# A change to a kernel

A Trainium2 kernel in raw Bass for eight cores. Each change is traced through the code before it is run; then its result is given, and at the end why.

## The inputs

From the reference program:

~~~python
D_MODEL = 1024
BATCH = 16
SEQ = 2048
DEPTH = 1
HEAD_DIM = 64
HEADS_PER_GROUP = 8
DILATED_GROUPS = ((128, 1), (512, 4), (2048, 16))
N_ATTN_HEADS = HEADS_PER_GROUP * len(DILATED_GROUPS)
ATTN_QKV_WIDTH = N_ATTN_HEADS * HEAD_DIM
ATTN_OUT_WIDTH = HEADS_PER_GROUP * HEAD_DIM
N_FOURIER_GROUPS = 4
FOURIER_GROUP_DIM = 128
FOURIER_WIDTH = N_FOURIER_GROUPS * FOURIER_GROUP_DIM
D_FF = 4 * D_MODEL
NUM_BUCKETS = 32
REL_MAX_DISTANCE = 1024
Q_OFF = 0
K_OFF = Q_OFF + ATTN_QKV_WIDTH
V_OFF = K_OFF + ATTN_QKV_WIDTH
F_OFF = V_OFF + ATTN_QKV_WIDTH
GA_OFF = F_OFF + FOURIER_WIDTH
GF_OFF = GA_OFF + D_MODEL
IN_WIDTH = GF_OFF + D_MODEL
DEEPNORM_ALPHA = (2 * DEPTH) ** 0.25
DEEPNORM_BETA = (8 * DEPTH) ** -0.25
LN_EPS = 1e-5
NEG_INF = -1e30
def setup_inputs(seed: int = 0) -> dict:
    key = jax.random.key(seed)
    ks = jax.random.split(key, 16)
    f32 = jnp.float32
    nrm = lambda k, shape, scale: jax.random.normal(k, shape, f32) * scale
    return {
        "x": nrm(ks[0], (BATCH, SEQ, D_MODEL), 1.0),
        "rel_bias": nrm(ks[1], (NUM_BUCKETS, N_ATTN_HEADS), 0.1),
        "w_in": nrm(ks[2], (DEPTH, D_MODEL, IN_WIDTH), D_MODEL ** -0.5),
        "w_fourier_out": nrm(ks[3], (DEPTH, FOURIER_WIDTH, D_MODEL), DEEPNORM_BETA * FOURIER_WIDTH ** -0.5),
        "w_attn_out": nrm(ks[4], (DEPTH, ATTN_OUT_WIDTH, D_MODEL), DEEPNORM_BETA * ATTN_OUT_WIDTH ** -0.5),
        "w_out": nrm(ks[5], (DEPTH, D_MODEL, D_MODEL), DEEPNORM_BETA * D_MODEL ** -0.5),
        "ln1_g": 1.0 + nrm(ks[6], (DEPTH, D_MODEL), 0.02),
        "ln1_b": nrm(ks[7], (DEPTH, D_MODEL), 0.02),
        "w_up": nrm(ks[8], (DEPTH, D_MODEL, D_FF), D_MODEL ** -0.5),
        "b_up": nrm(ks[9], (DEPTH, D_FF), 0.02),
        "w_down": nrm(ks[10], (DEPTH, D_FF, D_MODEL), DEEPNORM_BETA * D_FF ** -0.5),
        "b_down": nrm(ks[11], (DEPTH, D_MODEL), 0.02),
        "ln2_g": 1.0 + nrm(ks[12], (DEPTH, D_MODEL), 0.02),
        "ln2_b": nrm(ks[13], (DEPTH, D_MODEL), 0.02),
    }
~~~

## The kernel

This version passes the check below. Parts that the changes do not touch are left out, as marked.

~~~python
import numpy as np
import ml_dtypes
import concourse.bass as bass
import concourse.mybir as mybir
from concourse.bass_utils import run_bass_kernel_spmd
F32 = mybir.dt.float32
BF16 = mybir.dt.bfloat16
AF = mybir.ActivationFunctionType
ALU = mybir.AluOpType
NCORES = 8
S = 2048
D = 1024
NSEQ = 2
DFF = 4096
ALPHA = 2.0 ** 0.25
EPS = 1e-5
NEG = -30000.0
GROUPS = ((128, 1), (512, 4), (2048, 16))
POOL_BYTES = 206 * 1024
TABW = 16 * 512 + 8 * 128
class Res:
    __slots__ = ("name", "writers", "readers", "inherit", "excl")
    def __init__(self, name, inherit=(), excl=False):
        self.name = name
        self.excl = excl
        self.writers = []
        self.readers = []
        self.inherit = list(inherit)
class Op:
    __slots__ = ("eng", "fn", "deps", "dma", "sem", "val", "signal", "idx")
class KB:
    ENGS = ("pe", "act", "dve", "pool", "sp")
    def __init__(self, nc):
        self.nc = nc
        self.ops = {e: [] for e in self.ENGS}
        self.n = 0
        self.ndma = 0
        self.NDMASEM = 16
        self.nsw = 0
        self.dma_last = [None] * self.NDMASEM
        self.dma_cnt = [0] * self.NDMASEM
        self.out_dmas = []
    def op(self, eng, fn, reads=(), writes=(), dma=False, is_out=False):
        o = Op()
        o.eng, o.fn, o.dma, o.signal, o.idx = eng, fn, dma, False, self.n
        self.n += 1
        deps = []
        for r in reads:
            deps += r.inherit
            deps += r.writers
            if r.excl:
                deps += [q for q in r.readers if q.eng != eng]
        for r in writes:
            deps += r.inherit
            deps += r.writers
            deps += r.readers
        if dma and eng == "pool":
            o.sem, o.val = ("sw", self.nsw), 16
            self.nsw += 1
            o.signal = True
        elif dma:
            j = self.ndma % self.NDMASEM
            self.ndma += 1
            if self.dma_last[j] is not None:
                deps.append(self.dma_last[j])
            self.dma_cnt[j] += 1
            o.sem, o.val = j, 16 * self.dma_cnt[j]
            self.dma_last[j] = o
            o.signal = True
        else:
            o.sem, o.val = None, None
        seen = set()
        o.deps = []
        for d in deps:
            if d.idx in seen or d is o:
                continue
            seen.add(d.idx)
            if d.eng == "pe" and eng == "pe" and not d.dma:
                continue
            o.deps.append(d)
            d.signal = True
        for r in reads:
            r.readers.append(o)
        for r in writes:
            r.writers = [o]
            r.readers = []
            r.inherit = []
        self.ops[eng].append(o)
        if is_out:
            self.out_dmas.append(o)
        return o
    def emit(self):
        nc = self.nc
        esem = {e: nc.alloc_semaphore("s_" + e) for e in self.ENGS}
        dsem = {j: nc.alloc_semaphore("d_%d" % j) for j in range(self.NDMASEM)}
        for j in range(self.nsw):
            dsem[("sw", j)] = nc.alloc_semaphore("w_%d" % j)
# ... lines 98 to 106 left out
        def run(e, eng):
            waited = {}
            for o in self.ops[e]:
                for d in o.deps:
                    if d.dma:
                        key, sem, val = ("d", d.sem), dsem[d.sem], d.val
                    else:
                        key, sem, val = ("e", d.eng), esem[d.eng], d.val
                    if waited.get(key, 0) >= val:
# ... lines 116 to 128 left out
            def _(eng):
                run("sp", eng)
            @block.scalar
            def _(eng):
                run("act", eng)
            @block.vector
            def _(eng):
                run("dve", eng)
            @block.gpsimd
            def _(eng):
                run("pool", eng)
            @block.tensor
            def _(eng):
                run("pe", eng)
class Mem:
    def __init__(self, nc):
        self.pool = nc.alloc_sbuf_tensor("pool", [128, POOL_BYTES // 4], F32)
        self.regions = []
        self.top = 0
        self.htop = POOL_BYTES
        self.marks = []
    def mark(self):
        self.marks.append((self.top, len(self.regions)))
    def release(self):
        top, n = self.marks.pop()
        for i in range(n, len(self.regions)):
            self.regions[i][3] = False
        self.top = top
    def alloc(self, name, nbytes, nres=1, high=False):
        nbytes = (nbytes + 31) // 32 * 32
        if high:
            self.htop -= nbytes
            start = self.htop
        else:
            start = self.top
            self.top += nbytes
        assert self.top <= self.htop, (name, self.top, self.htop, nbytes)
        inherit = []
        for (s, e, rs, alive) in self.regions:
            if (not alive) and s < start + nbytes and start < e:
                for r in rs:
                    inherit += r.writers + r.readers + r.inherit
        rs = [Res("%s_%d" % (name, i), inherit) for i in range(nres)]
        self.regions.append([start, start + nbytes, rs, True])
        return start, rs
    def reuse(self, name, start, nbytes, nres=1):
        inherit = []
        for reg in self.regions:
            if reg[0] < start + nbytes and start < reg[1]:
                reg[3] = False
                for r in reg[2]:
                    inherit += r.writers + r.readers + r.inherit
        rs = [Res("%s_%d" % (name, i), inherit) for i in range(nres)]
        self.regions.append([start, start + nbytes, rs, True])
        return rs
    def add_late(self, ops, start, end):
        for (s, e, rs, alive) in self.regions:
            if alive and s < end and start < e:
                for r in rs:
                    r.inherit += ops
    def view(self, off, dtype, shape, parts=128, p0=0):
        n = 1
        for s_ in shape:
            n *= s_
        assert off % 4 == 0
        if dtype == F32:
            ap = self.pool[p0:p0 + parts, off // 4: off // 4 + n]
        else:
            assert n % 2 == 0
            ap = self.pool[p0:p0 + parts, off // 4: off // 4 + n // 2].bitcast(BF16)
        if len(shape) == 1:
            return ap
        names = ["a%d" % i for i in range(len(shape))]
        pat = "p (%s) -> p %s" % (" ".join(names), " ".join(names))
        kw = {names[i]: shape[i] for i in range(1, len(shape))}
        return ap.rearrange(pat, **kw)
def t5_buckets(rel):
    half = 16
    ret = np.where(rel > 0, half, 0)
    n = np.abs(rel)
    max_exact = half // 2
    n_f = np.maximum(n, 1).astype(np.float32)
    large = max_exact + (np.log(n_f / max_exact) / np.log(1024 / max_exact) * (half - max_exact)).astype(np.int32)
    large = np.minimum(large, half - 1)
    return (ret + np.where(n < max_exact, n, large)).astype(np.int32)
def build(debug=None, nseq=NSEQ):
    nc = bass.Bass("TRN2", target_bir_lowering=False)
    kb = KB(nc)
    mem = Mem(nc)
    def din(name, shape, dt=F32):
        return nc.dram_tensor(name, list(shape), dt, kind="ExternalInput").ap()
    x_d = din("x", [NSEQ, S, D])
    wqk_d = din("wqk", [12, 2, 128, 8, 128])
    wv_d = din("wv", [3, 128, 8, 512])
    wf_d = din("wf", [128, 8, 512])
    wg_d = din("wg", [16, 128, 8, 128])
    wao_d = din("wao", [128, 4, D])
# ... lines 226 to 238 left out
    out_d = nc.dram_tensor("out", [NSEQ, S, D], F32, kind="ExternalOutput").ap()
    dbg_d = None
    if debug is not None:
        dbg_d = nc.dram_tensor("dbg", list(debug[1]), debug[2], kind="ExternalOutput").ap()
    banks = [nc.alloc_psum_tensor("bank%d" % i, [128, 512], F32) for i in range(8)]
    bres = [Res("bank%d" % i, excl=True) for i in range(8)]
    bank_free = list(range(8))
    def next_bank():
        i = bank_free.pop(0)
        return banks[i], bres[i]
    def bfree(br):
        i = bres.index(br)
        assert i not in bank_free
        bank_free.append(i)
    def palloc(name, dtype, shape, parts=128, nres=1, high=False):
        n = 1
        for s_ in shape:
            n *= s_
        off, rs = mem.alloc(name, n * (4 if dtype == F32 else 2), nres, high)
        return mem.view(off, dtype, shape, parts), rs, off
    identf, identf_r, _ = palloc("identf", F32, [128])
    identb, identb_r, _ = palloc("identb", BF16, [128])
    onesf, onesf_r, _ = palloc("onesf", F32, [64])
    ccsc, ccsc_r, _ = palloc("ccsc", BF16, [256])
    pvec, pvec_r, _ = palloc("pvec", F32, [72])
    g2b, g2b_r, _ = palloc("g2b", F32, [D])
    b2b, b2b_r, _ = palloc("b2b", F32, [D])
    mhalf, mhalf_r, _ = palloc("mhalf", F32, [8])
    def dma(eng, out, in_, reads=(), writes=(), is_out=False):
        return kb.op(eng, lambda e: e.dma_start(out=out, in_=in_), reads, writes, dma=True, is_out=is_out)
    dma("sp", identf, identf_d, writes=identf_r)
    dma("sp", identb, identb_d, writes=identb_r)
# ... lines 271 to 280 left out
    def evac_copy(out, in_, reads, writes, scale=None, eng=None):
        if eng is None:
            eng = ("act", "dve")[evac_rr[0] % 2]
            evac_rr[0] += 1
        if eng == "act":
            if scale is None:
                return kb.op("act", lambda e: e.activation(out=out, in_=in_, func=AF.Copy), reads, writes)
            return kb.op("act", lambda e: e.activation(out=out, in_=in_, func=AF.Copy, scale=scale), reads, writes)
        if scale is None:
            return kb.op("dve", lambda e: e.tensor_copy(out=out, in_=in_), reads, writes)
        return kb.op("dve", lambda e: e.tensor_scalar(out=out, in0=in_, scalar1=scale, scalar2=None, op0=ALU.mult),
                     reads, writes)
    def mm(out, lhsT, rhs, start, stop, reads, writes, skip=False):
        if skip:
            return kb.op("pe", lambda e: e.matmul(out, lhsT, rhs, start=start, stop=stop, skip_group_check=True),
                         reads, writes)
        return kb.op("pe", lambda e: e.matmul(out, lhsT, rhs, start=start, stop=stop), reads, writes)
    def tr(out, in_, reads, writes):
        return kb.op("pe", lambda e: e.transpose(out, in_, identf), list(reads) + identf_r, writes)
    class Ring:
        def __init__(self, n, nbuf, load):
            self.n, self.nbuf, self.load, self.nxt = n, nbuf, load, 0
        def need(self, k):
            lim = min(self.n - 1, k + self.nbuf - 1)
            while self.nxt <= lim:
                self.load(self.nxt, self.nxt % self.nbuf)
                self.nxt += 1
    wout_s = nc.dram_tensor("wout_s", [128, 8 * D], BF16).ap()
    wup_s = nc.dram_tensor("wup_s", [8, 128, 8 * 512], BF16).ap()
    wdn_s = nc.dram_tensor("wdn_s", [8, 128, 32 * 128], BF16).ap()
    wout_sr = [Res("wout_s")]
    wup_sr = [Res("wup_s%d" % i) for i in range(8)]
    wdn_sr = [Res("wdn_s%d" % i) for i in range(8)]
    cast_jobs = [(wup_s[i], wup_d[i].rearrange("p c n -> p (c n)"), [wup_sr[i]]) for i in range(8)]
    cast_jobs.insert(2, (wout_s, wout_d.rearrange("p c n -> p (c n)"), wout_sr))
    cast_jobs += [(wdn_s[i], wdn_d[i].rearrange("p c n -> p (c n)"), [wdn_sr[i]]) for i in range(8)]
    def emit_scratch_casts(n):
        for _ in range(n):
            if cast_jobs:
                o_, i_, r_ = cast_jobs.pop(0)
                dma("pool", o_, i_, writes=r_)
    den_s = nc.dram_tensor("den_s", [1, 2 * S], F32).ap()
    rden_s = nc.dram_tensor("rden_s", [1, 2 * S], F32).ap()
    den_sr = [Res("den_s")]
    rden_sr = [Res("rden_s")]
    class _Stop(Exception):
        pass
    def finish_debug(ap, rs):
        dma("sp", dbg_d, ap, reads=rs, is_out=True)
        raise _Stop()
    late_stores = []
    try:
        for s in range(nseq):
            mem.mark()
            mem.mark()
            xT, xT_r, _ = palloc("xT", BF16, [8, S], nres=16)
            attnT, attnT_r, _ = palloc("attnT", BF16, [4, S], nres=4)
            xs, xs_r, _ = palloc("xs", F32, [3, D], nres=3, high=True)
            xs_ring = Ring(16, 3, lambda k, b: dma("sp", xs[:, b, :], x_d[s, k * 128:(k + 1) * 128, :],
                                                   writes=[xs_r[b]]))
            xs_ring.need(0)
            if late_stores:
                n0 = kb.n
                for fn_ in late_stores[0]:
                    fn_()
                late_ops = [o for o in kb.ops["sp"] if o.idx >= n0]
                mem.add_late(late_ops, late_stores[1], late_stores[2])
                late_stores.clear()
            mem.mark()
            wv, wv_r, wv_off = palloc("wv", BF16, [2, 8, 512], nres=2)
            wf = mem.view(wv_off, BF16, [8, 512])
            wf_r = []
            mem.mark()
            tab, tab_r, _ = palloc("tab", BF16, [TABW])
            V, V_r, _ = palloc("V", BF16, [3, 16, 8, 65], nres=3)
            Vm = V.rearrange("p g c h e -> p (g c h) e")[:, :, 64:65]
            kb.op("dve", (lambda Vm: lambda e: e.memset(Vm, 1.0))(Vm), writes=V_r)
            wqk, wqk_r, _ = palloc("wqk", BF16, [2, 2, 8, 128], nres=2)
            pair_order = [4 * g + pp for pp in range(4) for g in range(3)]
            def load_wqk(k, b):
                dma("pool", wqk[:, b], wqk_d[pair_order[k]].rearrange("a p c n -> p a c n"), writes=[wqk_r[b]])
            wqk_ring = Ring(12, 2, load_wqk)
            wv_ring = Ring(3, 2, lambda k, b: dma("pool", wv[:, b], wv_d[k], writes=[wv_r[b]]))
            dma("pool", wv[:, 0], wv_d[0], writes=[wv_r[0]])
            wv_ring.nxt = 1
            dma("pool", wqk[:, 0], wqk_d[pair_order[0]].rearrange("a p c n -> p a c n"), writes=[wqk_r[0]])
            wqk_ring.nxt = 1
            dma("pool", tab, tab_d, writes=tab_r)
            wv_ring.need(0)
            wqk_ring.need(0)
            late = []
            def v_chunk(g, d, nkc, c):
                for _ in v_chunk_steps(g, d, nkc, c, None):
                    pass
            def v_chunk_steps(g, d, nkc, c, eng):
                seg, kc = c // nkc, c % nkc
                t0 = (128 * kc) * d + seg
                bk, br = next_bank()
                for dc in range(8):
                    if d == 1:
                        lhsT = xT[:, dc, t0:t0 + 128]
                    else:
                        lhsT = xT[:, dc, t0:t0 + 127 * d + 1:d]
                    mm(bk[:, :], lhsT, wv[:, g % 2, dc, :], dc == 0, dc == 7, xT_r + [wv_r[g % 2]], [br])
                    if dc == 7:
                        def ev(bk=bk, br=br):
                            evac_copy(V[:, g, c, :, 0:64], bk[:, :].rearrange("p (h e) -> p h e", h=8), [br],
                                      [V_r[g]], eng=eng)
                            bfree(br)
                        if eng is None:
                            ev()
                        else:
                            late.append(ev)
                    yield
            for tt in range(16):
                xs_ring.need(tt)
                b = tt % 3
                for half in range(2):
                    bk, br = next_bank()
                    for j in range(4):
                        dc = half * 4 + j
                        tr(bk[:, j * 128:(j + 1) * 128], xs[:, b, dc * 128:(dc + 1) * 128], [xs_r[b]], [br])
                    evac_copy(xT[:, half * 4:half * 4 + 4, tt * 128:(tt + 1) * 128],
                              bk[:, :].rearrange("p (j t) -> p j t", j=4), [br], [xT_r[tt]])
                    bfree(br)
                if tt >= 1:
                    v_chunk(0, 1, 16, tt - 1)
            v_chunk(0, 1, 16, 15)
            if debug is not None and debug[0] == "xT" and s == 0:
                finish_debug(xT, xT_r)
            kb.op("act", lambda e: e.activation(out=tab, in_=tab, func=AF.Exp), tab_r, tab_r)
            for reg in mem.regions:
                if reg[0] >= mem.htop:
                    reg[3] = False
            mem.htop = POOL_BYTES
            acc, acc_r, _ = palloc("acc", F32, [2, S], parts=65, nres=2)
            qk, qk_r, _ = palloc("qk", BF16, [2, 2, S], nres=4)
            PT, PT_r, _ = palloc("PT", BF16, [4, 512], nres=4)
            rd, rd_r, _ = palloc("rd", F32, [32])
            rbc, rbc_r, _ = palloc("rbc", F32, [2, S], parts=64)
            def norm_dma():
                dma("sp", den_s, acc[64:65, :, :].rearrange("o e t -> o (e t)"), reads=acc_r, writes=den_sr)
                dma("sp", rd, den_s.rearrange("o (p j) -> (o p) j", j=32), reads=den_sr, writes=rd_r)
                kb.op("dve", lambda e: e.reciprocal(out=rd, in_=rd), rd_r, rd_r)
                dma("sp", rden_s.rearrange("o (p j) -> (o p) j", j=32), rd, reads=rd_r, writes=rden_sr)
                dma("sp", rbc.rearrange("p e t -> p (e t)"), rden_s.to_broadcast([64, 2 * S]), reads=rden_sr, writes=rbc_r)
            def norm_mul(pp_):
                for e2 in range(2):
                    for tq in range(4):
                        cs = slice(tq * 512, (tq + 1) * 512)
                        kb.op("dve", (lambda cs, e2: lambda e: e.tensor_tensor(
                            out=attnT[64 * e2:64 * e2 + 64, pp_, cs], in0=acc[0:64, e2, cs], in1=rbc[:, e2, cs],
                            op=ALU.mult))(cs, e2), [acc_r[e2]] + rbc_r, [attnT_r[pp_]])
            pt_cnt = [0]
            pending_norm = None
            pairs = [(pp, g) for pp in range(4) for g in range(3)]
            def proj_steps(k, eng=None):
                d = GROUPS[pairs[k][1]][1]
                wb = k % 2
                wqk_ring.need(k)
                for which in range(2):
                    for tq in range(4):
                        bk, br = next_bank()
                        for dc in range(8):
                            mm(bk[:, :], wqk[:, wb, which, dc, :], xT[:, dc, tq * 512:(tq + 1) * 512],
                               dc == 0, dc == 7, xT_r + [wqk_r[wb]], [br])
                            if dc == 7:
                                dst = qk[:, wb, which, :].rearrange("p (r l) -> p r l", r=d)[
                                    :, :, tq * 512 // d:(tq + 1) * 512 // d]
                                src = bk[:, :].rearrange("p (m r) -> p r m", r=d)
                                def ev(dst=dst, src=src, bk=bk, br=br, which=which):
                                    evac_copy(dst, src, [br], [qk_r[wb * 2 + which]],
                                              scale=(0.125 if which == 0 else None), eng=eng)
                                    bfree(br)
                                if eng is None:
                                    ev()
                                else:
                                    late.append(ev)
                            yield
            def v_steps(g, eng=None):
                d = GROUPS[g][1]
                wv_ring.need(g)
                for c in range(16):
                    for _ in v_chunk_steps(g, d, S // d // 128, c, eng):
                        yield
            def dense_for(k):
                if k < 2:
                    for _ in v_steps(k + 1, "act"):
                        yield
                if k + 1 < len(pairs):
                    for _ in proj_steps(k + 1, "act"):
                        yield
            NDENSE = [192, 192] + [64] * 9 + [0]
            for _ in proj_steps(0):
                pass
            for pair_i, (pp, g) in enumerate(pairs):
                if True:
                    win, d = GROUPS[g]
                    L = S // d
                    nkc = L // 128
                    wb = pair_i % 2
                    def make_head(e2, g=g, d=d, L=L, nkc=nkc, pp=pp, wb=wb):
                        hg = 2 * pp + e2
                        h = 8 * g + hg
                        b0 = 64 * e2
                        qT = qk[b0:b0 + 64, wb, 0, :]
                        kT = qk[b0:b0 + 64, wb, 1, :]
                        qkres = [qk_r[wb * 2], qk_r[wb * 2 + 1]]
                        visits = []
                        for c in range(16):
# ... lines 491 to 493 left out
                            if d == 16:
                                bank_i, bcol = c // 4, 128 * (c % 4)
                            else:
                                bank_i, bcol = c // 2, 256 * (c % 2) + j0
                            visits.append((c, seg * L + qa, qb - qa, j0, bank_i, bcol))
# ... lines 499 to 501 left out
                        def emit_qk(bi):
                            bk, br = next_bank()
                            sbanks[bi] = (bk, br)
                            first = True
                            for (c, q0, w, j0, bank_i, bcol) in visits:
                                if bank_i != bi:
                                    continue
                                mm(bk[:, bcol:bcol + w], kT[:, c * 128:(c + 1) * 128], qT[:, q0:q0 + w],
                                   first, False, qkres, [br], skip=True)
                                first = False
                        def emit_exp(bi, pb):
                            bk, br = sbanks.pop(bi)
                            vs = [v for v in visits if v[4] == bi]
                            c0 = min(v[5] for v in vs)
                            c1 = max(v[5] + v[2] for v in vs)
                            kb.op("act", lambda e: e.activation(out=PT[:, pb, c0:c1], in_=bk[:, c0:c1], func=AF.Exp),
                                  [br], [PT_r[pb]])
                            bfree(br)
                            if d == 16:
                                pv = PT[:, pb, :].rearrange("p (a b) -> p a b", a=4)
                                tcols = tab[:, 8192 + 128 * hg:8192 + 128 * hg + 128].unsqueeze(1).to_broadcast(
                                    [128, 4, 128])
                            else:
                                pv = PT[:, pb, c0:c1]
                                tcols = tab[:, 512 * h + c0:512 * h + c1]
                            kb.op("dve", lambda e: e.tensor_tensor(out=pv, in0=pv, in1=tcols, op=ALU.mult),
                                  [PT_r[pb]] + tab_r, [PT_r[pb]])
                        def emit_pv(bi, pb, pend):
                            vs = [v for v in visits if v[4] == bi]
                            for (c, q0, w, j0, bank_i, bcol) in vs:
                                pos = q0
                                while pos < q0 + w:
                                    ot = pos // 512
                                    end = min(q0 + w, (ot + 1) * 512)
                                    if ot not in otile:
                                        otile[ot] = next_bank() + (True,)
                                    ob, obr, first = otile[ot]
                                    otile[ot] = (ob, obr, False)
                                    mm(ob[0:65, pos - ot * 512:end - ot * 512], V[:, g, c, hg, :],
                                       PT[:, pb, bcol + pos - q0:bcol + end - q0],
                                       first, False, [V_r[g], PT_r[pb]], [obr], skip=True)
                                    pos = end
                            nxt = [v for v in visits if v[4] > bi]
                            lim = nxt[0][1] if nxt else S
                            for ot in sorted(otile):
                                if (ot + 1) * 512 <= lim:
                                    ob, obr, _f = otile.pop(ot)
                                    def merge(ot=ot, ob=ob, obr=obr):
                                        if g == 0:
                                            av = acc[:, e2, ot * 512:(ot + 1) * 512]
                                            kb.op("dve", lambda e: e.tensor_copy(out=av, in_=ob[0:65, :]),
                                                  [obr], [acc_r[e2]])
                                        elif g == 1:
                                            av = acc[:, e2, ot:S:4]
                                            kb.op("dve", lambda e: e.tensor_tensor(out=av, in0=ob[0:65, :], in1=av, op=ALU.add),
                                                  [obr, acc_r[e2]], [acc_r[e2]])
                                        else:
                                            av = acc[:, e2, :].rearrange("p (n r) -> p r n", r=16)[:, 4 * ot:4 * ot + 4, :]
                                            src = ob[0:65, :].rearrange("p (j n) -> p j n", j=4)
                                            kb.op("dve", lambda e: e.tensor_tensor(out=av, in0=src, in1=av, op=ALU.add),
                                                  [obr, acc_r[e2]], [acc_r[e2]])
                                        bfree(obr)
                                    pend.append(merge)
                            if not nxt:
                                assert not otile
                        return nb, emit_qk, emit_exp, emit_pv
                    heads = [make_head(0), make_head(1)]
                    items = [(hd, bi) for hd in heads for bi in range(hd[0])]
                    LA = 2
                    for it in items[:LA]:
                        it[0][1](it[1])
                    dense = dense_for(pair_i)
                    per = NDENSE[pair_i] // len(items)
                    if pair_i >= 1:
                        emit_scratch_casts(1)
                    if pending_norm is not None:
                        norm_mul(pending_norm)
                        pending_norm = None
                    pend = []
                    last = None
                    for ii, it in enumerate(items):
                        pb = pt_cnt[0] % 4
                        pt_cnt[0] += 1
                        it[0][2](it[1], pb)
                        for fn in late:
                            fn()
                        late.clear()
                        for mfn in pend:
                            mfn()
                        pend = []
                        if ii + LA < len(items):
                            nx = items[ii + LA]
                            nx[0][1](nx[1])
                        for _ in range(per):
                            next(dense, None)
                        if last is not None:
                            last[0][0][3](last[0][1], last[1], pend)
                        last = (it, pb)
                    for _ in dense:
                        pass
                    for fn in late:
                        fn()
                    late.clear()
                    last[0][0][3](last[0][1], last[1], pend)
                    for mfn in pend:
                        mfn()
                    if pair_i == 1:
                        wf_r.extend(mem.reuse("wf", wv_off, 8 * 512 * 2))
                        dma("pool", wf, wf_d, writes=wf_r)
                if g == 2:
                    norm_dma()
                    pending_norm = pp
            norm_mul(pending_norm)
            emit_scratch_casts(2)
            mem.release()
            if debug is not None and debug[0] == "attnT" and s == 0:
                finish_debug(attnT, attnT_r)
            reft, reft_r, _ = palloc("reft", BF16, [4, S], nres=4)
            wao, wao_r, _ = palloc("wao", BF16, [4, D])
            wfo, wfo_r, _ = palloc("wfo", BF16, [4, D])
            dma("pool", wao, wao_d, writes=wao_r)
            dma("pool", wfo, wfo_d, writes=wfo_r)
            mem.mark()
            UT, UT_r, _ = palloc("UT", BF16, [4, S], nres=16)
            UTe, UTe_r, _ = palloc("UTe", BF16, [4, S // 2])
            UTo, UTo_r, _ = palloc("UTo", BF16, [4, S // 2])
            AB, AB_r, _ = palloc("AB", BF16, [8, 4, 256], nres=1)
            a1024, a1024_r, _ = palloc("a1024", BF16, [4, 128], parts=1)
            c1024, c1024_r, _ = palloc("c1024", BF16, [S], parts=1)
            dftb, dftb_r, _ = palloc("dftb", BF16, [2, 8, 512], nres=2)
            dma("sp", c1024, c1024_d, writes=c1024_r)
            dft_ring = Ring(8, 2, lambda k, b: dma("sp", dftb[:, b], dft_d[k // 2, k % 2], writes=[dftb_r[b]]))
            dft_ring.need(0)
            for gq in range(4):
                for tq in range(4):
                    bk, br = next_bank()
                    for dc in range(8):
                        mm(bk[:, :], wf[:, dc, gq * 128:(gq + 1) * 128], xT[:, dc, tq * 512:(tq + 1) * 512],
                           dc == 0, dc == 7, xT_r + wf_r, [br])
                    evac_copy(UT[:, gq, tq * 512:(tq + 1) * 512], bk[:, :], [br], [UT_r[gq * 4 + tq]], eng="act")
                    bfree(br)
            H = S // 2
            kb.op("dve", lambda e: e.tensor_tensor(out=UTe[:, :, 1:H], in0=UT[:, :, 1:H], in1=UT[:, :, S - 1:H:-1],
                                                   op=ALU.add), UT_r, UTe_r)
            kb.op("dve", lambda e: e.tensor_copy(out=UTe[:, :, 0:1], in_=UT[:, :, 0:1]), UT_r, UTe_r)
            kb.op("dve", lambda e: e.tensor_tensor(out=UTo[:, :, 1:H], in0=UT[:, :, 1:H], in1=UT[:, :, S - 1:H:-1],
                                                   op=ALU.subtract), UT_r, UTo_r)
            kb.op("dve", lambda e: e.memset(UTo[:, :, 0:1], 0.0), (), UTo_r)
            bk, br = next_bank()
            for gq in range(4):
                mm(bk[0:1, gq * 128:(gq + 1) * 128], UT[:, gq, H:H + 1], ccsc[:, 0:128], True, True,
                   UT_r + ccsc_r, [br], skip=True)
            evac_copy(a1024, bk[0:1, :].rearrange("p (g n) -> p g n", g=4), [br], a1024_r, eng="act")
            bfree(br)
            for c in range(8):
                for gp in range(2):
                    bk, br = next_bank()
                    for j in range(2):
                        gq = gp * 2 + j
                        mm(bk[:, j * 256:j * 256 + 128], UTe[:, gq, c * 128:(c + 1) * 128], ccsc[:, 0:128], True, True,
                           UTe_r + ccsc_r, [br], skip=True)
                        mm(bk[:, j * 256 + 128:(j + 1) * 256], UTo[:, gq, c * 128:(c + 1) * 128], ccsc[:, 128:256],
                           True, True, UTo_r + ccsc_r, [br], skip=True)
                    evac_copy(AB[:, c, gp * 2:gp * 2 + 2, :], bk[:, :].rearrange("p (j n) -> p j n", j=2), [br], AB_r)
                    bfree(br)
            li = 0
            for kt in range(4):
                fb = [next_bank() for _ in range(4)]
                for cs_ in range(2):
# ... lines 671 to 673 left out
                    for c in range(8):
                        for gq in range(4):
                            mm(fb[gq][0][:, :], AB[:, c, gq, cs_ * 128:(cs_ + 1) * 128], dftb[:, b, c, :],
                               cs_ == 0 and c == 0, False, AB_r + [dftb_r[b]], [fb[gq][1]])
                for gq in range(4):
                    mm(fb[gq][0][:, :], a1024[0:1, gq, :], c1024[0:1, kt * 512:(kt + 1) * 512], False, True,
                       a1024_r + c1024_r, [fb[gq][1]])
                for gq in range(4):
                    evac_copy(reft[:, gq, kt * 512:(kt + 1) * 512], fb[gq][0][:, :], [fb[gq][1]], [reft_r[gq]])
                    bfree(fb[gq][1])
            mem.release()
            emit_scratch_casts(20)
            if debug is not None and debug[0] == "reft" and s == 0:
                finish_debug(reft, reft_r)
            mergedT, mergedT_r, mergedT_off = palloc("mergedT", BF16, [8, S], nres=8, high=True)
            wout, wout_r, _ = palloc("wout", BF16, [8, D], high=True)
            wup, wup_r, _ = palloc("wup", BF16, [2, 8, 512], nres=2, high=True)
            dma("sp", wout, wout_s, reads=wout_sr, writes=wout_r)
            wup_ring = Ring(32, 2, lambda k, b: dma("sp", wup[:, b], wup_s[k % 8], reads=[wup_sr[k % 8]],
                                                    writes=[wup_r[b]]))
            wup_ring.need(0)
            mem.mark()
            wg, wg_r, _ = palloc("wg", BF16, [4, 8, 128], nres=4)
            gts, gts_r, _ = palloc("gts", BF16, [2, 2, 512], nres=4)
# ... lines 698 to 701 left out
            for dc in range(8):
                wg_ring.need(dc)
                wslots = [2 * (dc % 2), 2 * (dc % 2) + 1]
                for tq in range(4):
# ... lines 706 to 732 left out
                    kb.op("dve", (lambda gbuf, dc, cs: lambda e: e.tensor_tensor(
                        out=mergedT[:, dc, cs], in0=t12[:, gbuf, 0, :], in1=t12[:, gbuf, 1, :], op=ALU.add))(gbuf, dc, cs),
                        [t12_r[gbuf * 2], t12_r[gbuf * 2 + 1]], [mergedT_r[dc]])
            mem.release()
            mem.release()
            mem.release()
            if debug is not None and debug[0] == "mergedT" and s == 0:
                finish_debug(mergedT, mergedT_r)
            mem.mark()
            xr, xr_r, _ = palloc("xr", F32, [3, D], nres=3)
            z1, z1_r, _ = palloc("z1", F32, [2, D], nres=2)
# ... lines 744 to 798 left out
            def ln1_tr(tq, sub, zb):
                ab = tq % 2
                for half in range(2):
# ... lines 802 to 805 left out
                    for j in range(4):
                        dc = half * 4 + j
                        for (dst, dst_r, so, bo) in ((h1T[:, dc, sub * 128:(sub + 1) * 128], h1T_r[dc], G1, B1),
                                                     (ah1T[:, ab, dc, sub * 128:(sub + 1) * 128], ah1T_r[ab * 8 + dc], AG1, AB1)):
                            if half == 0:
                                kb.op("act", (lambda bk, j, dc, dst, so, bo: lambda e: e.activation(
# ... lines 812 to 814 left out
                                    [br] + pvec_r, [dst_r])
                            else:
                                kb.op("dve", (lambda bk, j, dc, dst, so, bo: lambda e: e.tensor_scalar(
                                    out=dst, in0=bk[:, j * 128:(j + 1) * 128],
# ... lines 819 to 822 left out
            def ln2(tq):
                for sub in range(4):
                    ln2_sub(tq, sub)
            def ln2_sub(tq, sub):
                ab = tq % 2
                if True:
                    tt = tq * 4 + sub
                    tok = slice(tt * 128, (tt + 1) * 128)
# ... lines 831 to 859 left out
                    kb.op("pool", lambda e: e.tensor_tensor(
                        out=zn2[:, zb, 512:1024], in0=zn2[:, zb, 512:1024], in1=b2b[:, 512:1024], op=ALU.add),
                        [zn2_r[zb]] + b2b_r, [zn2_r[zb]])
                    stores.append((lambda dst, srcap, rs: lambda: dma("sp", dst, srcap, reads=rs, is_out=True))(
                        out_d[s, tok, :], zn2[:, zb, :], [zn2_r[zb]]))
            def up_fg(tq, fg):
# ... lines 866 to 881 left out
            def down_dc(tq, dc):
                ab = tq % 2
                k = tq * 8 + dc
                wdn_ring.need(k)
                db = k % 2
                bk, br = next_bank()
                for fc in range(32):
                    mm(bk[:, :], wdn[:, db, fc, :], hidT[:, fc, :], fc == 0, fc == 31, hidT_r + [wdn_r[db]], [br])
                kb.op("dve", (lambda bk, dc, ab: lambda e: e.scalar_tensor_tensor(
                    out=ah1T[:, ab, dc, :], in0=bk[:, :], scalar=pvec[:, BDN + dc:BDN + dc + 1], in1=ah1T[:, ab, dc, :],
                    op0=ALU.add, op1=ALU.add))(bk, dc, ab), [br, ah1T_r[ab * 8 + dc]] + pvec_r, [ah1T_r[ab * 8 + dc]])
                bfree(br)
            pend = None
            for sub in range(4):
                zb = ln1_mix(0, sub)
                if pend is not None:
                    ln1_tr(0, pend[0], pend[1])
                pend = (sub, zb)
            ln1_tr(0, pend[0], pend[1])
            if debug is not None and debug[0] == "h1T":
                finish_debug(h1T, h1T_r)
            for tq in range(4):
                for fg in range(8):
                    up_fg(tq, fg)
                    if tq > 0 and 2 <= fg < 6:
                        stores.pop(0)()
                    if tq > 0 and fg < 4:
                        ln2_sub(tq - 1, fg)
                zbs = {}
# ... lines 911 to 921 left out
            if s + 1 < nseq:
                late_stores.extend([list(stores), zn2_off, zn2_off + 3 * D * 4])
                stores = []
            while stores:
                stores.pop(0)()
            mem.release()
            mem.release()
            for reg in mem.regions:
                if reg[0] >= mem.htop:
                    reg[3] = False
            mem.htop = POOL_BYTES
    except _Stop:
        pass
    kb.emit()
    return nc
def host_inputs(x, rel_bias, w_in, w_fourier_out, w_attn_out, w_out, ln1_g, ln1_b, w_up, b_up, w_down, b_down,
# ... lines 938 to 940 left out
    Q, K_, V_, F_, GA, GF = 0, 1536, 3072, 4608, 5120, 6144
    def tile_w(w):
        return np.ascontiguousarray(w.reshape(8, 128, -1).transpose(1, 0, 2))
    wqk = np.stack([np.stack([tile_w(w_in[:, Q + 128 * p:Q + 128 * (p + 1)]),
                              tile_w(w_in[:, K_ + 128 * p:K_ + 128 * (p + 1)])]) for p in range(12)])
    wv = np.stack([tile_w(w_in[:, V_ + 512 * g:V_ + 512 * (g + 1)]) for g in range(3)])
    wf = tile_w(w_in[:, F_:F_ + 512])
    wg = np.stack([tile_w(w_in[:, GA + 128 * i:GA + 128 * (i + 1)]) for i in range(16)])
    wao = np.ascontiguousarray(np.asarray(w_attn_out, f32)[0].reshape(4, 128, D).transpose(1, 0, 2))
# ... lines 950 to 962 left out
    for g, (win, d) in enumerate(GROUPS):
        bk = t5_buckets(rel * d)
        for hh in range(8):
# ... lines 966 to 969 left out
            else:
                tab[:, 512 * h:512 * h + 512] = np.tile(t_, (1, 2))
# ... lines 972 to 981 left out
    identb = np.eye(128).astype(ml_dtypes.bfloat16)
    def pp(v):
        return np.asarray(v, f32).reshape(-1, 128).T
    g1, b1 = np.asarray(ln1_g, f32)[0], np.asarray(ln1_b, f32)[0]
    pvec_parts = [pp(g1), pp(b1), None, None, pp(np.asarray(b_down, f32)[0]), pp(np.asarray(b_up, f32)[0])]
    shared = dict(wqk=wqk, wv=wv, wf=wf, wg=wg, wao=wao, wfo=wfo, wout=wout, wup=wup, wdn=wdn, tab=tab, dft=dft,
                  ccsc=ccsc, c1024=c1024, identf=identf, identb=identb,
                  g2b=np.ascontiguousarray(np.broadcast_to(np.asarray(ln2_g, f32)[0], (128, D))),
                  b2b=np.ascontiguousarray(np.broadcast_to(np.asarray(ln2_b, f32)[0], (128, D))))
    return shared, pvec_parts
_CACHE = {}
def kernel(x, rel_bias, w_in, w_fourier_out, w_attn_out, w_out, ln1_g, ln1_b, w_up, b_up, w_down, b_down,
# ... lines 994 to 1009 left out
    res = run_bass_kernel_spmd(nc, in_maps, core_ids=list(range(_ncores)))
    if _debug is not None:
        return res.results
    return np.concatenate([r["out"] for r in res.results], axis=0)
~~~

## The check

Each version is built for the chip and then run in the instruction-level simulator with its race detector on. The run must end, and the outputs must be finite and agree with the reference within bounds. A version can fail by a data race, a semaphore race, a deadlock, NaN or inf, wrong values, a read of memory that it has not written, or a refusal by the build. The simulator fills memory that was never written with NaN and refuses most reads of bytes that still belong to an earlier tile.

## Change 1, to the kernel above

~~~diff
--- before.py
+++ after.py
@@ -348,8 +348,6 @@
                 late_stores.clear()
             mem.mark()
             wv, wv_r, wv_off = palloc("wv", BF16, [2, 8, 512], nres=2)
-            wf = mem.view(wv_off, BF16, [8, 512])
-            wf_r = []
             mem.mark()
             tab, tab_r, _ = palloc("tab", BF16, [TABW])
             V, V_r, _ = palloc("V", BF16, [3, 16, 8, 65], nres=3)
@@ -413,18 +411,25 @@
                 if reg[0] >= mem.htop:
                     reg[3] = False
             mem.htop = POOL_BYTES
-            acc, acc_r, _ = palloc("acc", F32, [2, S], parts=65, nres=2)
-            qk, qk_r, _ = palloc("qk", BF16, [2, 2, S], nres=4)
+            acc0, acc0_r, _ = palloc("acc", F32, [2, S], parts=65, nres=2)
+            acc1 = mem.view(wv_off, F32, [2, S], parts=65)
+            acc1_r = []
+            accs = [(acc0, acc0_r), (acc1, acc1_r)]
+            qk, qk_r, qk_off = palloc("qk", BF16, [2, 2, S], nres=4)
+            wf = mem.view(qk_off, BF16, [8, 512])
+            wf_r = []
             PT, PT_r, _ = palloc("PT", BF16, [4, 512], nres=4)
             rd, rd_r, _ = palloc("rd", F32, [32])
             rbc, rbc_r, _ = palloc("rbc", F32, [2, S], parts=64)
-            def norm_dma():
+            def norm_dma(pp_):
+                acc, acc_r = accs[pp_ % 2]
                 dma("sp", den_s, acc[64:65, :, :].rearrange("o e t -> o (e t)"), reads=acc_r, writes=den_sr)
                 dma("sp", rd, den_s.rearrange("o (p j) -> (o p) j", j=32), reads=den_sr, writes=rd_r)
                 kb.op("dve", lambda e: e.reciprocal(out=rd, in_=rd), rd_r, rd_r)
                 dma("sp", rden_s.rearrange("o (p j) -> (o p) j", j=32), rd, reads=rd_r, writes=rden_sr)
                 dma("sp", rbc.rearrange("p e t -> p (e t)"), rden_s.to_broadcast([64, 2 * S]), reads=rden_sr, writes=rbc_r)
             def norm_mul(pp_):
+                acc, acc_r = accs[pp_ % 2]
                 for e2 in range(2):
                     for tq in range(4):
                         cs = slice(tq * 512, (tq + 1) * 512)
@@ -547,6 +552,7 @@
                                 if (ot + 1) * 512 <= lim:
                                     ob, obr, _f = otile.pop(ot)
                                     def merge(ot=ot, ob=ob, obr=obr):
+                                        acc, acc_r = accs[pp % 2]
                                         if g == 0:
                                             av = acc[:, e2, ot * 512:(ot + 1) * 512]
                                             kb.op("dve", lambda e: e.tensor_copy(out=av, in_=ob[0:65, :]),
@@ -574,9 +580,6 @@
                     per = NDENSE[pair_i] // len(items)
                     if pair_i >= 1:
                         emit_scratch_casts(1)
-                    if pending_norm is not None:
-                        norm_mul(pending_norm)
-                        pending_norm = None
                     pend = []
                     last = None
                     for ii, it in enumerate(items):
@@ -589,6 +592,9 @@
                         for mfn in pend:
                             mfn()
                         pend = []
+                        if ii == (10 if g == 0 else 4) and pending_norm is not None:
+                            norm_mul(pending_norm)
+                            pending_norm = None
                         if ii + LA < len(items):
                             nx = items[ii + LA]
                             nx[0][1](nx[1])
@@ -605,11 +611,13 @@
                     last[0][0][3](last[0][1], last[1], pend)
                     for mfn in pend:
                         mfn()
-                    if pair_i == 1:
-                        wf_r.extend(mem.reuse("wf", wv_off, 8 * 512 * 2))
+                    if pair_i == 2:
+                        acc1_r.extend(mem.reuse("acc1", wv_off, 2 * S * 4, nres=2))
+                    if pair_i == 10:
+                        wf_r.extend(mem.reuse("wf", qk_off, 8 * 512 * 2))
                         dma("pool", wf, wf_d, writes=wf_r)
                 if g == 2:
-                    norm_dma()
+                    norm_dma(pp)
                     pending_norm = pp
             norm_mul(pending_norm)
             emit_scratch_casts(2)
~~~

### Trace

1. The hunks in order.
- Hunk 1 removes `wf = mem.view(wv_off, ...)` and `wf_r = []` beside `wv`.
- Hunk 2 renames `acc` to `acc0`, and adds `acc1` as a view at `wv_off`, `acc1_r = []` and `accs`. It keeps `qk_off` and views `wf` at `qk_off`. `norm_dma` and `norm_mul` choose `accs[pp_ % 2]`.
- Hunk 3 makes `merge` choose `accs[pp % 2]`.
- Hunk 4 removes `norm_mul` from the head of a pair.
- Hunk 5 places it inside the item loop at `ii == 10` (g 0) or 4.
- Hunk 6 takes `acc1` over the `wv` bytes after pair 2, and takes `wf` over the `qk` bytes after pair 10, with the load.
- Hunk 7 passes `pp` to `norm_dma`.

2. `acc1` size and time. `wv` is `[2, 8, 512]` BF16, 16384 bytes per partition. `acc1` is `[2, S]` F32, 2*2048*4 = 16384 bytes, an exact fit. The last reads of `wv` come from `v_steps(2)`, drawn by `dense_for(1)` and drained by `for _ in dense: pass` in pair 1. The reuse comes at the end of pair 2. The first merge into `acc1` is in pair 3 (pp 1, g 0), a `tensor_copy` writing `acc1_r[e2]`, whose `inherit` holds the readers of `wv`. `acc1_r.extend(...)` mutates the same list that `accs` holds, so `acc_r[e2]` exists by then. Closed.

3. Are all 65 rows of `acc1` written before they are read? The g 0 merge copies `ob[0:65, :]` for every `ot` 0..3 and both heads, which covers `[65, 2, 2048]`. The g 1 and g 2 merges add later, and `norm_dma` reads row 64 after pair 5. Closed by the merge for g 0.

4. Does the moved `norm_mul` still run each time? `pending_norm` is set after pairs 2, 5, 8 and 11. The next pair (3, 6, 9) has g 0, where the printed bank rule `c // 2` gives 8 banks per head, so about 16 items, and `ii == 10` is reached. (`nb` itself is set in a line left out.) For pp 3 the call after the loop serves. `rbc` is rewritten by `norm_dma` only at the end of pair 5, after `norm_mul(0)` in pair 3, and the `rbc_r` readers order it.

5. Does alternation leave an accumulator overwritten too soon? During pair 3 the merges write `acc1` while `norm_mul(0)` reads `acc0`. `acc0` is next written in pair 6, by merges that depend on `acc0_r` readers, including `norm_mul(0)`. The multiply's operands are SBUF on VectorE, `acc[0:64]` and `rbc` both starting at partition 0, so the quadrants match. Closed.

6. `wf` over `qk` during pairs 10 and 11. `qk` is `[2, 2, 2048]` BF16, 16384 bytes; slot `wb = 0` is the first 8192 bytes. `wf` is 8*512*2 = 8192 bytes, exactly slot 0. Pair 10 has `wb = 0` and pair 11 has `wb = 1`. Pair 10's `dense_for` emits `proj_steps(11)` into slot 1. Pair 11 has no later projection. `mem.reuse` gathers the writers and readers of all four `qk_r`, so the load waits for pair 10's score matmuls. Closed for the load itself.

7. How long must `wf` live? Its readers are `mm(bk[:, :], wf[:, dc, gq * 128:...], ...)` in the Fourier phase, after `mem.release()`. Which mark does that release pop? The marks are two at the head of the sequence, one before `wv`, and one before `tab`. The first release pops the one before `tab`, so `self.top` goes back to the end of `wv`. `qk_off` lies above that mark. The old place `wv_off` lay below it and was not handed out again. Is the space at `qk_off` reallocated before those matmuls?

8. Offsets counted from the `tab` mark, bytes per partition:
- `tab`: 9216*2 = 18432, so 0..18432.
- `V`: 3*16*8*65*2 = 49920, up to 68352.
- `wqk`: 2*2*8*128*2 = 8192, up to 76544.
- `acc0`: 16384, up to 92928.
- `qk`: 92928..109312, so `wf` is 92928..101120.

After the release, from 0 again:
- `reft` 16384, `wao` 8192 (24576), `wfo` 8192 (32768).
- `UT` 16384 (49152), `UTe` 8192 (57344), `UTo` 8192 (65536).
- `AB` 8*4*256*2 = 16384 (81920), `a1024` 1024 (82944), `c1024` 4096 (87040).
- `dftb` 2*8*512*2 = 16384, so 87040..103424.

All sizes are multiples of 32, so no rounding enters. `dftb` slot 0 is 87040..95232 and slot 1 is 95232..103424. `wf` at 92928..101120 lies wholly inside them: 2304 bytes in slot 0 and 5888 in slot 1.

9. When is `dftb` written? `dft_ring.need(0)` has `lim = min(7, 0 + 2 - 1) = 1`, so it emits loads of slots 0 and 1 at once, before the `for gq` loop that reads `wf`. `mem.alloc` gives `dftb_r` the inherit of dead overlapping regions. The `wf` region was appended by `reuse` at an index beyond the mark's `n`, so `release` has set it dead and it counts. At that moment `wf_r` has one writer, the `wf` load, and no readers, because no matmul on it has been emitted. So each dft load waits for the `wf` load and the old `qk` and `acc0` users, and for none of the Fourier matmuls.

10. Is there another edge that would order them? A Fourier matmul lists `xT_r + wf_r` as reads and `[br]` as a write. `wf_r[0].writers` is the `wf` load alone; the later `dftb` write touches `dftb_r`, a different `Res`. So the matmul does not wait for the dft loads, and the loads do not wait for it. The bank's dependencies concern evacuations only. The loads are on SP and the matmuls on PE; the engines synchronise only through semaphores, as the Trainium skill's architecture page states. The `dma_last` chaining only delays a load behind earlier DMAs, none of which waits on these matmuls. The reads by 128 matmuls and the two writes are unordered.

11. Consequence of the overlap. The loads can land while the 16 groups run, so some groups multiply by DFT coefficients in place of `wf`. If they land first, all of `wf` is lost. The values would be finite and wrong, but the unordered write and read of the same SBUF bytes is present on every schedule. The bytes are always written, so no unwritten read arises here, and no wait cycle does either.

12. Remaining places. `wao` and `wfo` sit at 16384..32768 and do not touch `wf`. `acc1` is also marked dead by the release, but its bytes are below the mark, and `norm_mul(3)` is emitted before the release. SBUF growth in the attention phase is nil, as `acc1` and `wf` only borrow space. Lines in `run` and `emit` are left out; they realise the listed dependencies and cannot be assumed to add one.

13. Weighing. The accumulator half holds. The certain fault is `wf` placed above the released mark: `dftb` is allocated over it and loaded with no ordering against the `wf` matmuls. The race detector should meet it in the first sequence, ahead of the comparison of values, where wrong values would be the second symptom.

Verdict before the run: it fails with a data race (chance of passing: 3 in 100).

### Result

The version failed with a data race.

~~~text
RaceCondition: Single-core race (core 0)
WRITE(pool) without proper synchronization with prior op READ(pool) which is PE instruction #2121, but this WRITE is only synchronized with PE instructions through #2096. The current op is SDMA packets on HWDGE queue of SP (qSPDynamicHW) engines 0,1,2,3,4,5,6,7,8,9,10,11,12,13,14,15 (#39 on engine 0).
Prior Instruction I-20308 :  PE Matmult out=[dt.float32@bank3_set:[[512, 128], [1, 512]]] in=[dt.bfloat16@pool_set+6560:[[105472, 128], [1, 512]], dt.bfloat16@pool_set+84256:[[105472, 128], [1, 128]]] start_tensor_calc=True stop_tensor_calc=False tile_size=(128, 128) tile_position=(0, 0)  update:S[s_pe]++1
Current Instruction I-314 :  SP DMACopy out=[dt.bfloat16@pool_set+81312:[[105472, 128], [1, 4096]]] in=[dt.bfloat16@dft_set:[[4096, 128], [1, 4096]]] queue=qSPDynamicHW mode=Copy oob_is_err=True cce_op=AluOpType.bypass single_packet=False ant_dge_precooked=True  update:S[d_7]+=16
~~~

## Trying a fix

Steps 8 to 10 found it. I-314 writes `dftb` slot 0 from 81312*2 = byte 162624. Matmul I-20308, PE #2121, reads `wf` from 84256*2 = byte 168512, inside that slot. SP waited through PE #2096 only. The loads need the `wf` readers as dependencies.

~~~diff
--- before.py
+++ after.py
@@ -640,5 +640,4 @@
             dma("sp", c1024, c1024_d, writes=c1024_r)
             dft_ring = Ring(8, 2, lambda k, b: dma("sp", dftb[:, b], dft_d[k // 2, k % 2], writes=[dftb_r[b]]))
-            dft_ring.need(0)
             for gq in range(4):
                 for tq in range(4):
@@ -649,4 +648,7 @@
                     evac_copy(UT[:, gq, tq * 512:(tq + 1) * 512], bk[:, :], [br], [UT_r[gq * 4 + tq]], eng="act")
                     bfree(br)
+            for r in dftb_r:
+                r.inherit += wf_r[0].readers
+            dft_ring.need(0)
             H = S // 2
             kb.op("dve", lambda e: e.tensor_tensor(out=UTe[:, :, 1:H], in0=UT[:, :, 1:H], in1=UT[:, :, S - 1:H:-1],
~~~

Both first `dftb` loads now follow all 128 `wf` matmuls through `inherit`, while `wf` and both accumulators keep their places. No other tile written before those matmuls end overlaps `wf`, and no bytes are added. The matmuls need no DFT data, so no wait cycle arises. The remaining risk is the left-out ring call, likely a plain `need`, or a fault in the alternating accumulators that the race hid; both look small. Chance of passing: 92 in 100.

The patched version passed the check.

The report names only the load of slot 0; that slot 1 needs an edge too follows from the offsets in step 8. The pass shows that ordering both loads after the 128 `wf` readers is enough, not that each load needs every one of them: slot 0 covers the first 2304 bytes of `wf`, which 36 of the matmuls read, and slot 1 covers the rest, which the other 92 read. It was not run on a chip. The patch cures the fault. It keeps the `wf` load at the end of pair 10 and both accumulators, and gives up prefetching the first two `dftb` slots under the Fourier matmuls. The forecast's "likely a plain `need`" guesses at a left-out ring call. The run tested both hunks together, so neither is proven alone.

## Why change 1 failed

The deciding rule is in the code's bookkeeping. `mem.release()` marks regions dead and returns their bytes, and a later `palloc` inherits only the readers and writers recorded by then. A matmul emitted after it adds nothing to that list. The original kernel kept `wf` at `wv_off`, below the mark taken before `tab`, so its bytes were not handed out.

The hazard is there on a chip too: the Trainium skill's architecture page says engines synchronise only through semaphores, so matmuls may read DFT coefficients (not run).

The trace in hindsight. Steps 8 to 10 decided it and hold: the layout, the early `need(0)` and the missing edge. Step 1 miscounts: the diff has six hunks, and `norm_dma(pp)` stands in the sixth, with the two `reuse` lines. The result settles the doubt about `run` and `emit`: they added no order that covers this read. Step 4 leaned on the left-out `nb` for the 16 items. The wrong values forecast as a second symptom were not seen, since the race was reported first. The accumulator half is kept in the patched version, which passed.

To carry over. When a buffer is moved onto bytes inside a mark and release scope, compare its last read with the release, and check whether allocations after the release, with loads prefetched before that read is recorded, cover its bytes.
